# A change to a kernel

A Trainium2 kernel in raw Bass. Each change is traced through the code before it is run; then its result is given, and at the end why.

## The inputs

From the reference program:

~~~python
D_MODEL = 1024
BATCH = 1
SEQ = 256
DEPTH = 2
HEAD_DIM = 64
A_HEADS = 8
A_KV = 2
B_HEADS = 8
B_KV = 2
C_HEADS = 16
D_FF = 2816
GRID_W = 64
Q_BLOCK = 128
WINDOW = 128
NA_KH = 8
NA_KW = 16
ROPE_THETA = 10000.0
EPS = 1e-6
EVEN_IN = (A_HEADS + 2 * A_KV + B_HEADS + 2 * B_KV) * HEAD_DIM
EVEN_OUT = (A_HEADS + B_HEADS) * HEAD_DIM
ODD_IN = 3 * C_HEADS * HEAD_DIM
ODD_OUT = C_HEADS * HEAD_DIM
NEG_INF = -1e30
DEPTH_2 = 1
N_ATTN_HEADS = 8
ATTN_HEAD_DIM = 64
ATTN_WIDTH = N_ATTN_HEADS * ATTN_HEAD_DIM
N_REC_HEADS = 4
REC_HEAD_DIM = 128
REC_WIDTH = N_REC_HEADS * REC_HEAD_DIM
D_MIX = ATTN_WIDTH + REC_WIDTH
IN_COLS = 3 * ATTN_WIDTH + N_ATTN_HEADS + 4 * REC_WIDTH
CONV_WIDTH = 3
FOX_BLOCK = 128
HGRN_CHUNK = 64
LN_EPS = 1e-5
RMS_EPS = 1e-6
DEEPNORM_ALPHA = (2.0 * DEPTH_2) ** 0.25
DEEPNORM_BETA = (8.0 * DEPTH_2) ** -0.25
_drawn_inputs = setup_inputs
def setup_inputs(seed=0):
    out = dict(first_inputs(seed))
    for name, value in second_inputs(seed + 1).items():
        if name != "x":
            out[name + "_2"] = value
    return out
def setup_inputs(seed=0):
    import zlib
    import numpy as np
    out = dict(_drawn_inputs(seed))
    spreads = {}
    factors = {'a_q_norm': 6.509,
     'a_k_norm': 7.196,
     'b_sink': 8.0,
     'c_rel_bias': 3.087,
     'fox_f_bias_2': 4.666,
     'fox_norm_g_2': 3.433,
     'hgrn_norm_g_2': 6.089,
     'ln_mix_b_2': 2.846,
     'conv_b_2': 8.0,
     'ln_ffn_b_2': 2.737}
    for name, (base, spread) in spreads.items():
        noise = np.random.default_rng([zlib.crc32(name.encode()), seed]).standard_normal(out[name].shape)
        drawn = base * np.exp(spread * noise) if base else spread * noise
        out[name] = __import__('jax').numpy.asarray(drawn.astype(out[name].dtype))
    for name, factor in factors.items():
        out[name] = (out[name] * factor).astype(out[name].dtype)
    return out
~~~

## The kernel

This version passes the check below. Parts that the changes do not touch are left out, as marked.

~~~python
from contextlib import ExitStack
import numpy as np
import concourse.bass as bass
from concourse import mybir
F32 = mybir.dt.float32
F32R = mybir.dt.float32r
I32 = mybir.dt.int32
U32 = mybir.dt.uint32
ACT = mybir.ActivationFunctionType
ALU = mybir.AluOpType
AX_X = mybir.AxisListType.X
P = 128
# ... lines 13 to 15 left out
KC = DM // P
FF = 2816
UNIT = 2048
RING = 3
LOOKAHEAD = 2
FF_STEPS = FF // 256
# ... lines 22 to 34 left out
C_IDENT = 0
# ... lines 36 to 41 left out
C_N = C_LEVEL + 64 * len(LEVELS)
def constant_table():
# ... lines 44 to 75 left out
    for h in range(8):
        for part in range(2):
            t[64 * (h % 2) + 32 * part + h, C_FOX + h // 2] = 1
# ... lines 79 to 82 left out
def build(nc, io, out):
    ctx = ExitStack()
    with ctx:
# ... lines 86 to 93 left out
        raw = [sb(f"raw{n}", [P, UNIT]) for n in range(RING)]
        w_hi = [sb(f"w_hi{n}", [P, UNIT], F32R) for n in range(RING)]
        w_lo = [sb(f"w_lo{n}", [P, UNIT], F32R) for n in range(RING)]
# ... lines 97 to 103 left out
        consts = sb("consts", [P, C_N])
# ... lines 105 to 129 left out
        PS = ctx.enter_context(nc.psum_tensor("ps", [P, 8, 512], F32))
        ident = consts[:, C_IDENT:C_IDENT + P]
        def rope_tab(n, tb):
            at = C_ROPE + (n * TB + tb) * HD
            return consts[:, at:at + HD]
        win_mask = consts[:, C_WIN:C_WIN + TB * S]
        nb_mask = consts[:, C_NB:C_NB + S]
        causal_mask = consts[:, C_CAUSAL:C_CAUSAL + P + S]
        fox_pick = consts[:, C_FOX:C_FOX + 4]
        fox_col = [consts[:, C_FOX + 4 + n:C_FOX + 5 + n] for n in range(4)]
        mix_gain = consts[:, C_ROPE:C_ROPE + DM]
        wf = consts[:, C_NB:C_NB + 64].rearrange("p (k n) -> p k n", k=KC)
# ... lines 142 to 203 left out
        w_landed = [sem(f"w_landed{n}") for n in range(RING)]
        w_hi_ready = sem("w_hi_ready")
        w_lo_ready = sem("w_lo_ready")
        w_released = sem("w_released")
# ... lines 208 to 222 left out
        def split_hi(act, n, i=0):
            if isinstance(i, int) and n + 3 * i >= TOTAL_UNITS:
                return
            slot = n % RING
            act.wait_ge(w_landed[slot], 16 * i + 16 * loads(n))
            if n >= RING:
                act.wait_ge(w_released, 3 * i + (n - RING + 1))
            act.activation(w_hi[slot][:, :], raw[slot][:, :], ACT.Copy).then_inc(w_hi_ready, 1)
        def split_lo(dve, n, i=0):
            if isinstance(i, int) and n + 3 * i >= TOTAL_UNITS:
                return
            slot = n % RING
            dve.wait_ge(w_hi_ready, 3 * i + (n + 1))
            dve.tensor_tensor(w_lo[slot][:, :], raw[slot][:, :], w_hi[slot][:, :].bitcast(F32),
                              ALU.subtract).then_inc(w_lo_ready, 1)
        start_in = sem("start_in")
        start_hi = sem("start_hi")
# ... lines 240 to 250 stand in the diff
            dve.tensor_tensor(w_lo[0][:, f], raw[0][:, f], w_hi[0][:, f].bitcast(F32),
                              ALU.subtract).then_inc((start_lo, w_lo_ready)[part], 1)
        def load_start(sp, w):
            for part in range(2):
                rows = slice(part * DM // 2, (part + 1) * DM // 2)
                sp.dma_start(feat_view(raw[0])[:, 4 * part:4 * part + 4, :],
                             w[rows, 0:256].rearrange("(k p) n -> p k n", p=P)).then_inc((start_in, w_landed[0])[part], 16)
        def load_unit(sp, n, src, view, i=0):
            slot = n % RING
            if n >= RING:
                sp.wait_ge(w_lo_ready, 3 * i + (n - RING + 1))
            sp.dma_start(view(raw[slot]), src).then_inc(w_landed[slot], 16)
        def feat_view(w):
            return w[:, :].rearrange("p (k n) -> p k n", k=KC)
# ... lines 265 to 272 left out
        def load_ranges(sp, n, w, half, cols):
            slot = n % RING
            sp.wait_ge(w_lo_ready, n - RING + 1)
            for a, col in enumerate(cols):
                sp.dma_start(tok_view(raw[slot])[:, :, 256 * a:256 * a + 256],
                             w[half * 512:(half + 1) * 512, col:col + 256].rearrange("(k p) n -> p k n", p=P))\
                  .then_inc(w_landed[slot], 16)
        def down_src(w, row):
            return w[bass.ds(row, 256), :].rearrange("(k p) n -> p k n", p=P)
        def three(mm, o, ahi, alo, bhi, blo, first, last):
            mm(o, ahi, bhi, start=first, stop=False)
            mm(o, alo, bhi, start=False, stop=False)
            return mm(o, ahi, blo, start=False, stop=last)
        QUARTERS = [(0, 0), (1, 0), (0, 1), (1, 1)]
        def feat_unit(pe, n, bank, i=0, ready=None, between=None, parts=(0, 1)):
            slot = n % RING
            if 0 in parts:
                pe.wait_ge(w_lo_ready, 3 * i + (n + 1))
            for t in parts:
                if between is not None and t == 1:
                    between(pe)
                for k in range(KC):
                    if ready is not None and t == 0:
                        ready(pe, k)
                    a, b = feat_view(w_hi[slot]), feat_view(w_lo[slot])
                    last = three(pe.matmul, PS[:, bank, t * S:(t + 1) * S],
                                 a[:, k, t * P:(t + 1) * P], b[:, k, t * P:(t + 1) * P],
                                 h_hi[:, k, :], h_lo[:, k, :], k == 0, k == KC - 1)
            if 1 in parts:
                last.then_inc(w_released, 1)
        def feat_unit_first(pe, n, bank, norm):
# ... lines 304 to 306 left out
            else:
                pe.wait_ge(w_lo_ready, n + 1)
            a, b = feat_view(w_hi[slot]), feat_view(w_lo[slot])
            for half in range(2):
                if n == 0 and half == 1:
                    pe.wait_ge(w_lo_ready, 1)
                for t in range(2):
                    f = slice(t * P, (t + 1) * P)
                    for k in range(4 * half, 4 * half + 4):
                        if t == 0:
                            norm.ready(pe, k)
# ... lines 318 to 320 left out
                        last = pe.matmul(o, a[:, k, f], h_lo[:, k, :], start=False, stop=k == KC - 1,
                                         skip_group_check=True)
                    if norm.at and (half, t) == (0, 0):
                        norm.pe_turn(pe, 3)
            last.then_inc(w_released, 1)
        def wide_hi(pe, slot, t, bank, ks):
            a = feat_view(w_hi[slot])
            for k in ks:
                pe.matmul(PS[:, bank, :], a[:, k, t * P:(t + 1) * P], h_both[:, :, k, :],
                          start=k == 0, stop=False, skip_group_check=True)
        def wide_lo(pe, slot, t, bank, ks):
            b = feat_view(w_lo[slot])
            for k in ks:
                last = pe.matmul(PS[:, bank, 0:S], b[:, k, t * P:(t + 1) * P], h_hi[:, k, :],
                                 start=False, stop=k == KC - 1, skip_group_check=True)
            return last
        def wide_unit(pe, n, bank, i=0, between=None):
            slot = n % RING
            pe.wait_ge(w_hi_ready, 3 * i + (n + 1))
            for t in range(2):
                wide_hi(pe, slot, t, bank + t, range(KC))
            if between is not None:
                between(pe)
            pe.wait_ge(w_lo_ready, 3 * i + (n + 1))
            for t in range(2):
                last = wide_lo(pe, slot, t, bank + t, range(KC))
# ... lines 347 to 368 stand in the diff
            pe.wait_ge(w_lo_ready, n + 1)
            for half in range(2):
                norm.ready(pe, 4 * half)
                ks = range(4 * half, 4 * half + 4)
                for t in range(2):
                    wide_hi(pe, slot, t, t, ks)
                    last = wide_lo(pe, slot, t, t, ks)
                    if half == 0:
                        norm.pe_turn(pe, 2 + t)
            last.then_inc(w_released, 1)
        def feat_unit_halves(pe, n, bank, norm):
            slot = n % RING
            pe.wait_ge(w_lo_ready, n + 1)
            a, b = feat_view(w_hi[slot]), feat_view(w_lo[slot])
            for half in range(2):
                norm.ready(pe, 4 * half)
                for t in range(2):
                    f = slice(t * P, (t + 1) * P)
                    for k in range(4 * half, 4 * half + 4):
# ... lines 388 to 390 left out
                        last = pe.matmul(o, a[:, k, f], h_lo[:, k, :], start=False, stop=k == KC - 1,
                                         skip_group_check=True)
                    if half == 0:
                        norm.pe_turn(pe, 2 + t)
            last.then_inc(w_released, 1)
# ... lines 396 to 398 left out
        def tok_unit(pe, n, half, banks, ready=None, done=None, between=None, parts=(0, 1), src=None, off=0,
# ... lines 400 to 402 left out
            if 0 in parts:
                pe.wait_ge(w_lo_ready, n + 1)
            a, b = tok_view(w_hi[slot]), tok_view(w_lo[slot])
            for tb in parts:
                for pos, k in enumerate(order):
                    kk, at = 4 * half + k, 4 * half + pos
                    if ready is not None and tb == 0:
                        ready(pe, kk)
                    last = three(pe.matmul, PS[:, banks[tb], :],
                                 hi[:, kk - off, tb * P:(tb + 1) * P], lo[:, kk - off, tb * P:(tb + 1) * P],
                                 a[:, k, :], b[:, k, :], at == 0, at == KC - 1)
                if done is not None and tb == 0:
                    last.then_inc(done, 1)
                if between is not None and tb == 0:
                    between(pe)
            if 1 in parts:
                last.then_inc(w_released, 1)
        def tok_quarters(pe, n, banks, ready, src, pos, phase, order, done):
            slot = n % RING
            hi, lo = src
            if 0 in pos:
                pe.wait_ge(w_lo_ready, n + 1)
            a, b = tok_view(w_hi[slot]), tok_view(w_lo[slot])
            for tb in range(TB):
                for p in pos:
                    k, at = order[p], 4 * phase + p
                    if tb == 0:
                        ready(pe, 4 * phase + k)
                    last = three(pe.matmul, PS[:, banks[tb], :], hi[:, k, tb * P:(tb + 1) * P],
                                 lo[:, k, tb * P:(tb + 1) * P], a[:, k, :], b[:, k, :], at == 0, at == KC - 1)
                if tb == 0 and phase and 3 in pos:
                    last.then_inc(done, 1)
            if 3 in pos:
                last.then_inc(w_released, 1)
        def down_unit(pe, n, first, last_unit, i=0, between=None):
            hi, lo = (gu_last_hi, gu_last_lo) if last_unit else (gu_hi, gu_lo)
            slot = n % RING
            pe.wait_ge(w_lo_ready, 3 * i + (n + 1))
            a, b = down_view(w_hi[slot]), down_view(w_lo[slot])
            for q, (tb, half) in enumerate(QUARTERS):
                for k in range(2):
                    last = three(pe.matmul, PS[:, 4 + 2 * tb + half, :],
# ... lines 445 to 447 left out
                if last_unit and q < 3:
                    last.then_inc(bank_done, 1)
                    if between is not None:
                        between(pe, q)
            return last.then_inc(w_released, 1)
# ... lines 453 to 474 left out
        class LateNorm:
# ... lines 476 to 495 left out
            def pe_turn(self, pe, q):
                tb, half = QUARTERS[q]
                self.x_wait(pe, q)
                if self.banks[q] in self.banks[:q]:
                    pe.wait_ge(self.lo, 16 * self.at + 4 * self.banks.index(self.banks[q]) + 4)
                for k in range(4):
                    kk = 4 * half + k
                    m = pe.transpose(self.sums(q, k), X[:, tb, kk * P:(kk + 1) * P], ident)
                m.then_inc(self.turned, 1)
            def ready(self, pe, k):
                pe.wait_ge(self.lo, 16 * self.at + (5 + k if k < 4 else 9 + k))
            def act_square(self, act, q):
                tb, half = QUARTERS[q]
                self.x_wait(act, q)
                f = slice(half * 512, (half + 1) * 512)
                act.activation(XN[:, tb, f], X[:, tb, f], ACT.Square, scale=1.0 / 32.0,
                               accum_out=ss[:, 2 * half + tb:2 * half + tb + 1]).then_inc(self.square, 1)
            def act_hi(self, act, q):
                tb, half = QUARTERS[q]
                act.wait_ge(self.turned, 4 * self.at + q + 1)
                for k in range(4):
                    kk = 4 * half + k
                    m = act.activation(h_hi[:, kk, tb * P:(tb + 1) * P], self.sums(q, k), ACT.Copy,
# ... lines 519 to 526 left out
            def dve_lo(self, dve, q):
                tb, half = QUARTERS[q]
                dve.wait_ge(self.hi, 4 * self.at + q + 1)
                for k in range(4):
                    kk = 4 * half + k
                    at = slice(tb * P, (tb + 1) * P)
# ... lines 533 to 549 left out
            def pe_wide(self, pe):
                self.wait_rs(pe)
                for tb in range(TB):
                    m = pe.transpose(PS[:, self.wide_bank, tb * P:(tb + 1) * P], rs_tok[:, tb:tb + 1].to_broadcast([P, P]), ident)
                m.then_inc(self.wide_turned, 1)
            def act_wide(self, act):
                act.wait_ge(self.wide_turned, self.wides)
                act.activation(rs_wide[:, :], PS[:, self.wide_bank, 0:S], ACT.Copy).then_inc(self.wide_ready, 1)
# ... lines 558 to 561 left out
        class Norm:
# ... lines 563 to 570 left out
            def pe_turn(self, pe, q):
                tb, half = QUARTERS[q]
                pe.wait_ge(self.normed, self.at * 4 + q + 1)
                for k in range(4):
                    kk = 4 * half + k
                    m = pe.transpose(PS[:, self.banks[q], k * P:(k + 1) * P], self.src[:, tb, kk * P:(kk + 1) * P], ident)
                m.then_inc(self.turned, 1)
            def pe(self, pe, half=None):
                for q, tb, half in self.quarters(half):
# ... lines 580 to 582 left out
                    for k in range(4):
                        kk = 4 * half + k
                        m = pe.transpose(PS[:, self.banks[q], k * P:(k + 1) * P], self.src[:, tb, kk * P:(kk + 1) * P], ident)
                    m.then_inc(self.turned, 1)
            def ready(self, pe, k):
                if k in (0, 4):
                    pe.wait_ge(self.lo, self.at * 4 + (2 if k == 0 else 4))
            def act(self, act, half=None):
                for q, tb, half in self.quarters(half):
                    act.wait_ge(self.turned, self.at * 4 + q + 1)
                    act.activation(h_hi[:, 4 * half:4 * half + 4, tb * P:(tb + 1) * P],
                                   PS[:, self.banks[q], :].rearrange("p (k t) -> p k t", k=4), ACT.Copy)\
# ... lines 595 to 604 left out
        class Ffn:
# ... lines 606 to 625 left out
                u = self.u0
                if u:
                    load_unit(sp, u, feat_src(self.wg, 0), feat_view)
                load_unit(sp, u + 1, feat_src(self.wu, 0), feat_view)
                load_unit(sp, u + 2, feat_src(self.wg, 256), feat_view)
                load_unit(sp, u + 3, feat_src(self.wu, 256), feat_view)
                load_unit(sp, u + 4, down_src(self.wd, 0), down_view)
                with sp.Fori(0, FF_STEPS - 2) as i:
                    load_unit(sp, u + 5, feat_src(self.wg, i * 256 + 512), feat_view, i)
                    load_unit(sp, u + 6, feat_src(self.wu, i * 256 + 512), feat_view, i)
                    load_unit(sp, u + 7, down_src(self.wd, i * 256 + 256), down_view, i)
                load_unit(sp, u + 3 * FF_STEPS - 1, down_src(self.wd, FF - 256), down_view)
            def pe(self, pe, following=None):
                u = self.u0
                if self.conv:
# ... lines 641 to 647 stand in the diff
                pe.wait_ge(self.gulo_done, self.b + 1)
                down_unit(pe, u + 4, True, False)
                with pe.Fori(0, FF_STEPS - 2) as i:
                    self.up(pe, u + 5, 0, i, i + 2)
                    self.up(pe, u + 6, 1, i, i + 2)
                    pe.wait_ge(self.gulo_done, i + (self.b + 2))
                    down_unit(pe, u + 7, False, False, i)
                pe.wait_ge(self.gulo_done, self.b + FF_STEPS)
                def turns(pe, q):
                    if q:
                        following.pe_turn(pe, q - 1)
                down_unit(pe, u + 3 * FF_STEPS - 1, False, True, between=None if following is None else turns)
                if following is not None:
                    following.pe_turn(pe, 2)
            def up(self, pe, n, which, i, free, between=None):
# ... lines 663 to 665 left out
            def act_second_halves(self, act, which, at):
                act.wait_ge(w_released, self.u0 + 1 + which + at)
                o = (conv_u[:, which] if self.conv else (ffn_act, ffn_up)[which]).rearrange("p (t s) -> p t s", t=2)
                act.activation(o, PS[:, 2 * which:2 * which + 2, S:2 * S], ACT.Copy)                   .then_inc((self.gate_second, self.up_second)[which], 1)
# ... lines 670 to 697 left out
            def act_step(self, act, i, first):
# ... lines 699 to 720 left out
                last = isinstance(i, int) and i == FF_STEPS - 1
                split_first = not last
# ... lines 723 to 725 left out
                if not first and not last:
                    act.wait_ge(w_released, u + 3 * r + 5)
                hi = gu_last_hi if last else gu_hi[:, :, :]
                act.activation(hi, ffn_gu.rearrange("p (t s) -> p t s", t=2), ACT.Copy)\
# ... lines 730 to 739 left out
            def dve_step(self, dve, i, first):
# ... lines 741 to 766 left out
                last = isinstance(i, int) and i == FF_STEPS - 1
                split_first = not last
# ... lines 769 to 771 left out
                hi, lo = (gu_last_hi, gu_last_lo) if last else (gu_hi[:, :, :], gu_lo[:, :, :])
# ... lines 773 to 776 left out
            def dve(self, dve, then=None, following=None):
# ... lines 778 to 785 left out
                for q, (tb, half) in enumerate(QUARTERS):
                    if q == 3:
                        dve.wait_ge(w_released, self.u0 + 3 * FF_STEPS)
# ... lines 789 to 801 left out
        class OutProj:
            def __init__(self, name, w, ready, after, at, banks, alpha=None, src=None, passes=None):
                self.u0, self.w, self.ready, self.after, self.alpha = first_unit[name], w, ready, after, alpha
# ... lines 805 to 810 left out
            def pe(self, pe, j, following=None, parts=(0, 1)):
                half, c = divmod(j, 2)
                def turns(pe):
                    following.pe_turn(pe, 0)
                    following.pe_turn(pe, 1)
                src, off, order = (self.src, 0, (0, 1, 2, 3)) if self.passes is None else \
                    (self.passes[half][1], 0, (0, 2, 1, 3))
                tok_unit(pe, self.u0 + j, half, self.banks[c], ready=self.ready if c == 0 else None,
                         done=out_bank_done if half else None, between=None if following is None else turns,
                         parts=parts, src=src, off=off, order=order)
                if following is not None:
                    following.pe_turn(pe, 2)
            def pe_depth(self, pe, j, pos):
                phase, c = divmod(j, 2)
                hi, lo = self.passes[phase][1]
                at = slice(4 * phase, 4 * phase + 4) if phase else slice(0, 4)
                tok_quarters(pe, self.u0 + j, self.banks[c], self.ready, (hi[:, at], lo[:, at]), pos, phase,
# ... lines 828 to 830 left out
            def dve(self, dve, j, then=None, following=None, split=True):
# ... lines 832 to 836 left out
                for tb in range(TB):
                    if tb == 0:
                        dve.wait_ge(out_bank_done, self.done_before + c + 1)
                    else:
                        dve.wait_ge(w_released, self.u0 + j + 1)
# ... lines 842 to 852 left out
        class Proj:
# ... lines 854 to 893 left out
            def pe(self, pe, n, parts=(0, 1)):
# ... lines 895 to 898 left out
                ready = self.norm.ready if n < 2 and j == n else None
                def turn(pe):
                    self.norm.pe_turn(pe, 3)
# ... lines 902 to 907 left out
                elif isinstance(chunk, Proj.Feat):
                    feat_unit(pe, self.u0 + n, chunk.bank, ready=ready, parts=parts,
                              between=self.norm.pe_wide if self.feat_first and n == 1 else None)
                else:
                    tok_unit(pe, self.u0 + n, j, (chunk.bank, chunk.bank + 1), ready=ready, parts=parts,
# ... lines 913 to 917 left out
            def act(self, act, n, split=True):
# ... lines 919 to 926 left out
                if self.late and isinstance(chunk, Proj.Feat):
                    act.wait_ge(self.dve_out, c + 1)
                    act.activation(chunk.out, chunk.scaled, ACT.Copy).then_inc(self.act_out, 1)
                    return
                act.wait_ge(w_released, self.u0 + n + 1)
                if self.late:
                    self.norm.wait_rs(act)
                    for tb in range(1 if chunk.lo is None else TB):
                        m = act.activation(chunk.out[:, tb, :], src[:, tb, :], ACT.Copy, scale=rs_tok[:, tb:tb + 1])
                    m.then_inc(self.act_out, 1)
                elif chunk.lo is not None:
                    act.activation(chunk.out, src, ACT.Copy).then_inc(self.act_out, 1)
                else:
                    act.activation(chunk.out[:, 0, :], src[:, 0, :], ACT.Copy).then_inc(self.act_out, 1)
            def dve(self, dve, n, split=True):
# ... lines 942 to 946 left out
                dve.wait_ge(w_released, self.u0 + n + 1)
# ... lines 948 to 973 left out
        class Attention:
# ... lines 975 to 1047 left out
            def pe_turn(self, pe, g):
                pe.wait_ge(self.scaled, g + 1)
                self.pe_blocks(pe, g)
            def pe_blocks(self, pe, g):
# ... lines 1052 to 1056 left out
                for n, (kb, tb) in enumerate(blocks):
                    m = pe.transpose(bank[:, n * P:(n + 1) * P],
                                     self.p(g)[:, tb * S + kb * P:tb * S + (kb + 1) * P], ident)
# ... lines 1060 to 1077 left out
            def pe(self, pe, s):
                if 3 <= s <= self.n + 2:
                    self.pe_turn(pe, s - 3)
# ... lines 1081 to 1132 left out
            def act_scale(self, act, g):
                act.wait_ge(self.inverse, g + 1)
                for tb in range(TB):
                    p = self.p(g)[:, tb * S:(tb + 1) * S]
                    m = act.activation(p, p, ACT.Copy, scale=rinv[:, g, tb:tb + 1])
                m.then_inc(self.scaled, 1)
            def act_turned(self, act, g):
# ... lines 1140 to 1143 left out
                act.activation(hi[:, 0:n], bank[:, 0:n], ACT.Copy).then_inc(self.pt_hi_ready, 1)
# ... lines 1145 to 1151 left out
            def halves(self, pair):
                for a in range(2):
                    rows = slice(a * HD, (a + 1) * HD)
# ... lines 1155 to 1163 left out
            def act_out(self, act, pair):
                act.wait_ge(self.out_ready, 2 * pair + 2)
                if self.outs is not None:
                    hi, _, src = self.outs(pair)
                    act.activation(hi, src, ACT.Copy).then_inc(self.hi, 1)
                    return
                for rows, src in self.halves(pair):
                    m = act.activation(self.out_hi[rows, pair, :], src, ACT.Copy)
# ... lines 1172 to 1247 left out
            def ready(self, pe, k):
                if self.outs is not None:
                    half, c = divmod(k, 4)
                    pe.wait_ge(self.lo, 4 * half + 2 * (c % 2) + 2)
                else:
                    pe.wait_ge(self.lo, k + 1)
        class EvenTurn:
# ... lines 1255 to 1275 left out
            def unit_done(self, eng, n):
                eng.wait_ge(w_released, self.proj.u0 + n + 1)
            def act_banded_q(self, act):
                self.unit_done(act, 1)
                self.proj.norm.wait_rs(act)
                act.activation(even_q_raw[:, 1, :], PS[:, 7, :], ACT.Copy, scale=rs_tok[:, 1:2]).then_inc(self.banded_q_in, 1)
            def act_kv(self, act):
                self.unit_done(act, 3)
                for tb in range(TB):
                    act.activation(even_kv_raw[:, tb, :], PS[:, 4 + tb, :], ACT.Copy, scale=rs_tok[:, tb:tb + 1])\
                       .then_inc(self.kv_in, 1)
            def act_v(self, act):
                act.wait_ge(self.kv_in, TB)
                for twin in range(2):
                    act.activation(even_v_hi[:, :, :, twin], even_v_src, ACT.Copy).then_inc(self.v_hi, 1)
            def act_axial_q(self, act):
                self.unit_done(act, 5)
                act.wait_ge(self.rotated, 1)
                for tb in range(TB):
                    act.activation(even_q_raw[:, tb, :], PS[:, 6 + tb, :], ACT.Copy, scale=rs_tok[:, tb:tb + 1])\
# ... lines 1296 to 1303 left out
            def dve_banded_q(self, dve):
# ... lines 1305 to 1310 left out
                for half in range(2):
                    f, g = slice(32 * half, 32 * half + 32), slice(32 - 32 * half, 64 - 32 * half)
# ... lines 1313 to 1321 left out
            def pool_banded_q(self, pool):
# ... lines 1323 to 1327 left out
                for half in range(2):
                    f, g = slice(32 * half, 32 * half + 32), slice(32 - 32 * half, 64 - 32 * half)
# ... lines 1330 to 1332 left out
            def dve_banded_k(self, dve):
# ... lines 1334 to 1337 left out
                for tb in range(TB):
                    cos, sin = rope_tab(2, tb), rope_tab(3, tb)
                    dve.tensor_tensor(t1[:, tb], x[:, tb], cos.unsqueeze(1).to_broadcast([P, 2, HD]), ALU.mult)
                    for half in range(2):
                        f, g = slice(32 * half, 32 * half + 32), slice(32 - 32 * half, 64 - 32 * half)
# ... lines 1343 to 1352 left out
            def axial_products(self, eng, link, tb):
                eng.wait_ge(self.axial_q_in, tb + 1)
                t1, t2 = (z[:, tb, :].rearrange("p (h d) -> p h d", d=HD) for z in (rope_t1, rope_t2))
                for heads, x, part in ((slice(8, 10), even_kv_raw[:, tb, 0:128], 1), (slice(0, 8), even_q_raw[:, tb, :], 0)):
                    n = heads.stop - heads.start
                    x = x.rearrange("p (h d) -> p h d", d=HD)
                    cos, sin = gain_cos[:, tb, part], gain_sin[:, tb, part]
# ... lines 1360 to 1368 left out
            def tables(self, pool):
                pool.wait_ge(self.const, 32)
                for tb in range(TB):
                    for part in range(2):
                        pool.tensor_tensor(gain_cos[:, tb, part], rope_tab(0, tb), qk_gain[:, part], ALU.mult)
                        for half in range(2):
                            o, z = (y.rearrange("p (g a w) -> p g a w", a=2, w=16)[:, :, half, :]
                                    for y in (gain_sin[:, tb, part], rope_tab(1, tb)))
                            g = qk_gain[:, part].rearrange("p (g a w) -> p g a w", a=2, w=16)[:, :, 1 - half, :]
# ... lines 1378 to 1410 left out
            def pe_turn(self, pe, n):
                if n == 0:
                    pe.wait_ge(self.banded_q, 1)
                    pe.wait_ge(self.rotated, 1)
                elif n == 1:
                    pe.wait_ge(self.banded_k, 1)
                else:
                    pe.wait_ge(self.axial, TB)
                    pe.wait_ge(self.att.max_ready, 8)
                    pe.wait_ge(self.att.pt_lo_ready, 8)
                for slot in ((0, 1, 2, 3), (4,), (0, 1, 2, 3, 4))[n]:
                    bank = self.BANKS[slot // 2]
                    for tb in range(TB):
                        m = pe.transpose(PS[:, bank, (slot % 2) * S + tb * P:(slot % 2) * S + (tb + 1) * P],
                                         R[:, tb, slot * P:(slot + 1) * P], ident)
                    if slot % 2 or slot == 4:
                        m.then_inc(self.turned, 1)
            def groups(self, n):
                return [(3 * br + j, br, j) for br, j in (((0, 0), (0, 1)), ((0, 2),), ((1, 0), (1, 1), (1, 2)))[n]]
            def place(self, br, j):
                w = 2 if j < 2 else 1
                src = PS[:, self.BANKS[j], 0:w * S].rearrange("p (a s) -> p a s", a=w)
                at = slice(5 * br + 2 * j, 5 * br + 2 * j + w)
                return QK_hi[:, at, :], even_lo(at), src
            def act_turn(self, act, n):
                for at, br, j in self.groups(n):
                    hi, _, src = self.place(br, j)
                    act.wait_ge(self.turned, at + 1)
                    act.activation(hi, src, ACT.Copy).then_inc(self.act_read, 1)
# ... lines 1440 to 1457 left out
        def stats_of(dve, ready):
            def stats(q, tb, half):
                dve.wait_ge(ready, q + 1)
                dve.bn_stats(bn[:, tb, half, :], X[:, tb, half * 512:(half + 1) * 512]).then_inc(stats_done, 1)
            return stats
        def layer_norm(dve, at, g, b, rows_in, done, norm=None):
# ... lines 1464 to 1470 left out
            for tb, half in QUARTERS:
                f = slice(half * 512, (half + 1) * 512)
# ... lines 1473 to 1477 left out
        class FinalNorms:
# ... lines 1479 to 1486 left out
            def stats_of(self, dve, g_norm, rows_in):
                def stats(q, tb, half):
                    f = slice(half * 512, (half + 1) * 512)
# ... lines 1490 to 1495 left out
            def dve(self, dve, g, b, done, norm):
# ... lines 1497 to 1504 left out
                for tb, half in QUARTERS:
                    f = slice(half * 512, (half + 1) * 512)
# ... lines 1507 to 1513 left out
        class FoxGates:
# ... lines 1515 to 1529 left out
            def pool_load(self, pool):
                pool.wait_ge(bias_masked, 1)
                pool.dma_start(wf, io["w_in_2"][0, :, FA:FA + 8].rearrange("(k p) n -> p k n", p=P)).then_inc(self.wf_in, 16)
            def pool_zero(self, pool):
                pool.wait_ge(w_released, first_unit["ffn2_1"])
# ... lines 1535 to 1537 left out
            def act_wf(self, act):
                act.wait_ge(self.wf_in, 16)
                act.wait_ge(self.wf_zero, 1)
                act.activation(self.groups(wf_hi), self.source(), ACT.Copy).then_inc(self.wf_hi, 1)
# ... lines 1542 to 1546 left out
            def pe_gates(self, pe):
                pe.wait_ge(self.wf_lo, 1)
                n_emb.ready(pe, 4)
# ... lines 1550 to 1567 left out
            def pe_bias(self, pe, j, o):
                for tb, at in enumerate((0, S)):
                    n = (tb + 1) * P
                    for a in range(2):
                        rows = slice(64 * a, 64 * a + 40)
                        pe.matmul(o[a][:, at:at + n], fox_query[rows, tb * P:(tb + 1) * P], fox_key[rows, j, 0:n],
                                  start=tb == 0, stop=False, skip_group_check=True)
        class Recurrence:
# ... lines 1576 to 1617 left out
            def act_gates(self, act, fox, part):
                self.proj.wait_read(act, part + 1)
                f = slice(2 * part, 2 * part + 2)
                alink(act, act.activation(hg_d[:, f], hg_f[:, f], ACT.Abs))
                if part == 0:
# ... lines 1623 to 1650 left out
            def dve_diag(self, dve):
                dve.wait_ge(self.diag_done, 1)
                dve.wait_ge(self.read_done, 1)
                eye = ident.unsqueeze(1).to_broadcast([P, 4, P]).bitcast(U32)
# ... lines 1655 to 1723 left out
            def dve_level_read(self, dve, n):
# ... lines 1725 to 1729 left out
                mask = consts[:, C_LEVEL + 64 * n:C_LEVEL + 64 * (n + 1)].bitcast(U32)\
# ... lines 1731 to 1809 left out
        n_ffn1_0 = LateNorm(0, first_unit["ffn1_0"] + 1, 0, wides=1, **after_out)
# ... lines 1811 to 1825 left out
        def even_slot(g, slot, tokens):
            base = (g % 2) * HD
            return (QK_hi[base:base + HD, slot, tokens],
                    even_lo(slice(slot, slot + 1))[base:base + HD, 0, tokens])
        def even_q(g, tb):
            return even_slot(g, 5 * (g // 8) + (g % 8) // 2, slice(tb * P, (tb + 1) * P))
        def even_k(g):
            return even_slot(g, 5 * (g // 8) + 4, slice(0, S))
        def even_v(g, kb):
            return [z[:, 2 * kb + 1 - g // 8, g % 2].rearrange("p w d -> p (w d)") for z in (even_v_hi, even_v_lo)]
        def even_outs(pair):
            rows = slice((pair % 2) * HD, (pair % 2 + 1) * HD)
            hi, lo = (banded_hi, banded_lo) if pair < 4 else (h_hi[:, 4:8], h_lo[:, 4:8])
            c = (pair % 4) // 2
            at = slice(c, c + 3, 2)
# ... lines 1841 to 1844 left out
        def odd_slot(g, slot, tokens):
            rows = slice((g % 2) * HD, (g % 2 + 1) * HD)
            return QK_hi[rows, slot, tokens], odd_lo(slice(slot, slot + 1))[rows, 0, tokens]
        def fox_part(g, slot, lo, tokens):
            rows = slice((g % 2) * HD, (g % 2 + 1) * HD)
# ... lines 1850 to 1856 left out
        att_odd = Attention("att_odd", 16,
                            lambda g, tb: odd_slot(g, g // 2, slice(tb * P, (tb + 1) * P)),
                            lambda g: odd_slot(g, 8 + g // 2, slice(0, S)),
# ... lines 1860 to 1862 left out
        att_fox = Attention("att_fox", 8,
                            lambda g, tb: fox_part(g, 0, fox_q_lo, slice(tb * P, (tb + 1) * P)),
                            lambda g: fox_part(g, 4, fox_k_lo, slice(0, S)),
# ... lines 1866 to 1868 left out
        even_in = Proj("even_in", io["even_w_in"][0], n_mix_0,
                       [Tok(768, 6, 0, None), Tok(512, 4, 0, None, ranges=(512, 1280)), Tok(0, 6, 0, None)])
        even_turn = EvenTurn(even_in, att_even)
        def odd_qk(first, j, bank, free):
            at = slice(first + 2 * j, first + 2 * j + 2)
            return Feat((first // 8) * DM + j * 256, bank, free, QK_hi[:, at, :], odd_lo(at), odd_scaled(at))
        def odd_v(c, bank, free):
            f = slice(c * 512, (c + 1) * 512)
            return Tok(2 * DM + c * 512, bank, free, V_hi[:, :, f], odd_v_lo[:, :, f])
        odd_in = Proj("odd_in", io["odd_w_qkv"][0], n_mix_1,
                      [odd_qk(0, 0, 6, 0), odd_qk(8, 0, 7, 0), odd_qk(0, 1, 6, 1), odd_qk(8, 1, 7, 2), odd_v(0, 4, 0),
                       odd_qk(0, 2, 6, 3), odd_qk(8, 2, 7, 4), odd_v(1, 6, (6, 7)), odd_qk(0, 3, 6, 8), odd_qk(8, 3, 7, 8)])
        def rec_feat(col, j, bank, free, slot, lo=None):
            at = slice(slot + 2 * j, slot + 2 * j + 2)
# ... lines 1883 to 1885 left out
        rec_in = Proj("rec_in", io["w_in_2"][0], n_emb,
# ... lines 1887 to 1894 left out
        ffn1_0 = Ffn(0, "ffn1_0", io["ffn1_w_gate"][0], io["ffn1_w_up"][0], io["ffn1_w_down"][0], n_ffn1_0, n_mix_0.x_ready)
        even_out = OutProj("even_out", io["even_w_out"][0], att_even.ready, n_ffn2_0.x_ready, 0, ((6, 7), (5, 1)),
                           passes=((1, (banded_hi, banded_lo)), (0, (h_hi, h_lo))))
        ffn2_0 = Ffn(1, "ffn2_0", io["ffn2_w_gate"][0], io["ffn2_w_up"][0], io["ffn2_w_down"][0], n_ffn2_0, n_ffn1_1.x_ready)
        ffn1_1 = Ffn(2, "ffn1_1", io["ffn1_w_gate"][1], io["ffn1_w_up"][1], io["ffn1_w_down"][1], n_ffn1_1, n_mix_1.x_ready)
        odd_out = OutProj("odd_out", io["odd_w_out"][0], att_odd.ready, n_ffn2_1.x_ready, 1, ((6, 7), (0, 1)),
                          src=(QK_hi[:, 0:KC, :], T_r))
        ffn2_1 = Ffn(3, "ffn2_1", io["ffn2_w_gate"][1], io["ffn2_w_up"][1], io["ffn2_w_down"][1], n_ffn2_1, final_x)
        rec_proj = OutProj("rec_out", io["w_o_2"][0], n_gated.ready, mixed_x, 2, ((4, 5), (6, 7)), alpha=ALPHA)
        w_up = io["w_up_2"][0]
        conv_ffn = Ffn(4, "conv_ffn", w_up[:, 0:FF], w_up[:, FF:2 * FF], io["w_down_2"][0], n_conv, conv_x, conv=True)
        def start_fill(pe, count):
            for n in range(count):
                pe.transpose(PS[:, 7, 0:P], ident, ident)
# ... lines 1909 to 1951 left out
        ident_in = sem("ident_in")
        rows_in = sem("rows_in")
        rows_turned = sem("rows_turned")
        cols_ready = sem("cols_ready")
        sink_in = sem("sink_in")
        bias_in = sem("bias_in")
        bias_masked = sem("bias_masked")
        vec_in = sem("vec_in")
        vec2_in = sem("vec2_in")
        vec3_in = sem("vec3_in")
        out_stored = sem("out_stored")
        g_rows_in = sem("g_rows_in")
        g_turned = sem("g_turned")
        g_ready = sem("g_ready")
        g_rows = pt_sb[0:6 * KC, 1, 0, 0:P]
        conv_rows = pt_sb[0:44, 0, :, :].rearrange("p a b -> p (a b)").rearrange("p (a n) -> p a n", a=4)
# ... lines 1968 to 1976 stand in the diff
            even_in.sp(sp)
            even_out.sp(sp)
            ffn2_0.sp(sp)
            ffn1_1.sp(sp)
            odd_in.sp(sp)
            odd_out.sp(sp)
            ffn2_1.sp(sp)
            rec_in.sp(sp)
            rec_proj.sp(sp)
            conv_ffn.sp(sp)
            for q, (tb, half) in enumerate(QUARTERS):
                sp.wait_ge(out_x, q + 1)
                f = slice(half * 512, (half + 1) * 512)
                sp.dma_start(out[0, tb * P:(tb + 1) * P, f], X[:, tb, f]).then_inc(out_stored, 16)
            sp.wait_ge(out_stored, 16 * 4)
        @block.gpsimd
        def _(pool):
            def load_rel(part):
                for b in range(2):
                    src = bass.AP(tensor=io["c_rel_bias"].tensor, offset=8 * part * REL_H * REL_W + (5 - b) * REL_W - 48,
# ... lines 1997 to 2002 stand in the diff
            pool.dma_start(conv_rows[:, 3, :], io["conv_b_2"][0].rearrange("(k n) -> k n", n=P)).then_inc(rows_in, 16)
            pool.dma_start(sink[:, :], io["b_sink"][0].partition_broadcast(P)).then_inc(sink_in, 16)
            pool.memset(no_mask, 0.0).then_inc(even_turn.zeroed, 1)
            pool.memset(fbias[:, :], 0.0).then_inc(fox.zeroed, 1)
            pool.wait_ge(fox.zeroed, 1)
            for g in range(4):
                pool.dma_start(fbias[32 * g:32 * g + 8, :], io["fox_f_bias_2"][0].rearrange("(h a) -> h a", a=1))\
                    .then_inc(fox.bias_in, 16)
            pool.dma_start(qk_gain[:, 0], io["a_q_norm"][0].partition_broadcast(P)).then_inc(even_turn.const, 16)
            pool.dma_start(qk_gain[:, 1], io["a_k_norm"][0].partition_broadcast(P)).then_inc(even_turn.const, 16)
            pool.wait_ge(consts_in, 16)
            even_turn.tables(pool)
            for what, n in EVEN_GPSIMD:
                if what == "banded_q1":
# ... lines 2017 to 2026 left out
            pool.wait_ge(w_released, even_out.u0 + 2)
            pool.dma_start(mix_gain[:, 0:512], io["fox_norm_g_2"][0].partition_broadcast(P)).then_inc(gain_in, 16)
            pool.dma_start(mix_gain[:, 512:1024], io["hgrn_norm_g_2"][0].partition_broadcast(P)).then_inc(gain_in, 16)
            for part in range(2):
                if part:
                    load_rel(part)
                pool.wait_ge(bias_in, 16 * 2 * (part + 1))
                plink(pool, pool.tensor_scalar(rel_rows[:, :], rel_rows[:, :], 8.0, None, ALU.mult))
                for h in range(8):
                    for tb in range(TB):
                        row = rel_rows[:, REL_N * h + 2 * REL_W * (1 - tb):REL_N * (h + 1)]
                        row = bass.AP(tensor=row.tensor, offset=row.offset, ap=[list(row.ap[0]), [REL_W, 4], [1, GRID_W]])
                        m = pool.tensor_tensor(bias[:, 8 * part + h, tb, :].rearrange("p (a k) -> p a k", a=4), row,
                                               nb_mask.rearrange("p (a k) -> p a k", a=4), ALU.add)
                if part == 0:
# ... lines 2042 to 2051 left out
            pool.dma_start(rowvec[:, 0, :], io["final_norm"].partition_broadcast(P)).then_inc(vec_in, 16)
            pool.dma_start(rowvec[:, 1, :], io["ln_emb_g_2"].partition_broadcast(P)).then_inc(vec_in, 16)
            pool.dma_start(V[:, 0, :], io["ln_emb_b_2"].partition_broadcast(P)).then_inc(vec_in, 16)
# ... lines 2055 to 2058 left out
            pool.dma_start(rowvec[:, 1, :], io["ln_mix_b_2"][0].partition_broadcast(P)).then_inc(vec2_in, 16)
            rec_out.pool(pool)
            pool.wait_ge(att_fox.out_ready, 8)
            pool.dma_start(rowvec[:, 0, :], io["ln_mix_g_2"][0].partition_broadcast(P)).then_inc(vec2_in, 16)
            pool.wait_ge(n_conv.normed, 3 * 4)
            pool.dma_start(rowvec[:, 0, :], io["ln_ffn_g_2"][0].partition_broadcast(P)).then_inc(vec3_in, 16)
            pool.dma_start(rowvec[:, 1, :], io["ln_ffn_b_2"][0].partition_broadcast(P)).then_inc(vec3_in, 16)
            pool.wait_ge(vec3_in, 32)
        @block.scalar
        def _(act):
            for n, name in enumerate(("ffn1_norm", "mix_norm", "ffn2_norm")):
                act.dma_start(g_rows[16 * n:16 * (n + 1), :], io[name].rearrange("l (k p) -> (l k) p", p=P))\
                    .then_inc(g_rows_in, 16)
            act.wait_ge(ident_in, 16)
            act.activation(mv[:, :, 0], ident[:, 0:2], ACT.Copy)
            act.wait_ge(g_ready, 1)
# ... lines 2075 to 2081 stand in the diff
            ffn1_0.act(act)
            n_mix_0.act(act)
            act.wait_ge(sink_in, 16)
            for what, n in EVEN_SCALAR:
                if what == "split_hi":
                    split_hi(act, even_in.u0 + n)
                elif what == "banded_q1":
                    even_turn.act_banded_q(act)
                elif what == "kv":
                    even_turn.act_kv(act)
                elif what == "v":
                    even_turn.act_v(act)
                elif what == "axial_in":
                    even_turn.act_axial_q(act)
                elif what == "squares":
# ... lines 2097 to 2152 left out
        def _(dve):
# ... lines 2154 to 2156 left out
            for part in range(2):
                n_ffn1_0.dve_lo(dve, 2 * part)
                n_ffn1_0.dve_lo(dve, 2 * part + 1)
                split_lo_start(dve, part)
            split_lo(dve, 1)
            n_ffn1_0.dve_rs(dve)
# ... lines 2163 to 2232 left out
                    att_fox.dve_pair(dve, what, n)
                elif what == "fox_out":
                    rec_out.dve_fox(dve)
                elif what == "rec_sums":
                    rec_out.dve_sums(dve)
                elif what == "rec_out":
                    rec_out.dve(dve)
                elif what == "gated":
                    n_gated.dve(dve, half=n)
                elif what == "rec_proj":
                    rec_proj.dve(dve, n, stats_of(dve, mixed_x))
            layer_norm(dve, 1, rowvec[:, 0, :], rowvec[:, 1, :], vec2_in, n_conv.normed, n_conv)
            conv_ffn.dve(dve, stats_of(dve, conv_x))
            layer_norm(dve, 2, rowvec[:, 0, :], rowvec[:, 1, :], vec3_in, out_x)
# ... lines 2247 to 2258 stand in the diff
                    even_turn.pe_unit_ready(pe, n)
                    even_in.pe(pe, n, parts=(0, 1) if what == "unit" else (0,))
                elif what == "second":
                    even_in.pe(pe, n, parts=(1,))
                elif what == "rows":
                    pe.wait_ge(rows_in, 16 * 2)
                    for a in range(4):
                        m = pe.transpose(PS[:, 2, 44 * a:44 * (a + 1)], conv_rows[:, a, :],
                                         consts[0:44, C_IDENT:C_IDENT + 44])
                    m.then_inc(rows_turned, 1)
                elif what == "rope_turn":
                    even_turn.pe_turn(pe, n)
                elif what in ("scores", "turn", "values"):
                    if what == "scores":
# ... lines 2273 to 2306 left out
            n_emb.pe_turn(pe, 0)
            n_emb.pe_turn(pe, 1)
# ... lines 2309 to 2345 left out
            n_conv.pe_turn(pe, 0)
            n_conv.pe_turn(pe, 1)
# ... lines 2348 to 2353 left out
def kernel(**inputs):
# ... lines 2355 to 2359 left out
    arrays, io = {}, {}
    for name in _INS + ["consts"]:
        if name == "consts":
# ... lines 2363 to 2368 left out
        io[name] = nc.dram_tensor(f"in_{name}_dram", a.shape, _mybir.dt.from_np(a.dtype), kind="ExternalInput").ap()
    out = nc.dram_tensor("out_0_dram", (1, S, DM), F32, kind="ExternalOutput").ap()
    build(nc, io, out)
    r = _run(nc, [arrays], core_ids=[0])
    return r.results[0]["out_0_dram"]
~~~

## The check

Each version is built for the chip and then run in the instruction-level simulator with its race detector on. The run must end, and the outputs must be finite and agree with the reference within bounds. A version can fail by a data race, a semaphore race, a deadlock, NaN or inf, wrong values, a read of memory that it has not written, or a refusal by the build. The simulator fills memory that was never written with NaN and refuses most reads of bytes that still belong to an earlier tile. The race detector takes semaphore waits and drains, with what follows from them, as order. Queue order serves between TensorE's matmuls and transposes, except in the row-tile case below; on another engine it does not order a compute instruction's write after an earlier compute instruction's read, whatever the distance. It also counts as data races, when nothing orders them, two engines on one PSUM bank and 32-partition quadrant, reads included; two matmuls from different row tiles of one tiling mode into one bank and quadrant; and two Pool instructions in which different Q7 cores both read or both write the same 16 partitions, the cores being counted from each operand's start partition. A wait on an engine's compute instruction covers its earlier compute instructions. Most reads of SBUF or PSUM bytes last written under another tensor's name are refused, padding included.

## Change 1, to the kernel above

~~~diff
--- before.py
+++ after.py
@@ -240,11 +240,12 @@
         start_lo = sem("start_lo")
         def split_hi_start(act, part):
             f = slice(part * UNIT // 2, (part + 1) * UNIT // 2)
-            if part == 0:
-                act.wait_ge(start_in, 16)
-            else:
-                act.wait_ge(w_landed[0], 16)
-            act.activation(w_hi[0][:, f], raw[0][:, f], ACT.Copy).then_inc((start_hi, w_hi_ready)[part], 1)
+            act.wait_ge(start_in, 16)
+            act.activation(w_hi[0][:, f], raw[0][:, f], ACT.Copy).then_inc(start_hi, 1)
+        def split_hi_start_pool(pool, part):
+            f = slice(part * UNIT // 2, (part + 1) * UNIT // 2)
+            pool.wait_ge(w_landed[0], 16)
+            pool.tensor_copy(w_hi[0][:, f], raw[0][:, f]).then_inc(w_hi_ready, 1)
         def split_lo_start(dve, part):
             f = slice(part * UNIT // 2, (part + 1) * UNIT // 2)
             dve.wait_ge((start_hi, w_hi_ready)[part], 1)
@@ -347,22 +348,29 @@
             last.then_inc(w_released, 1)
         def wide_unit_first(pe, n, norm):
             slot = n % RING
-            if n == 0:
-                pe.wait_ge(start_lo, 1)
-            else:
-                pe.wait_ge(w_lo_ready, n + 1)
+            pe.wait_ge(w_lo_ready, n + 1)
             for half in range(2):
-                if n == 0 and half == 1:
-                    pe.wait_ge(w_lo_ready, 1)
                 ks = range(4 * half, 4 * half + 4)
                 for k in ks:
                     norm.ready(pe, k)
                     wide_hi(pe, slot, 0, 0, (k,))
                 wide_lo(pe, slot, 0, 0, ks)
-                if norm.at and half == 0:
+                if half == 0:
                     norm.pe_turn(pe, 3)
                 wide_hi(pe, slot, 1, 1, ks)
                 last = wide_lo(pe, slot, 1, 1, ks)
+            last.then_inc(w_released, 1)
+        def wide_unit_start(pe, norm):
+            for half in range(2):
+                ks = range(4 * half, 4 * half + 4)
+                pe.wait_ge((start_hi, w_hi_ready)[half], 1)
+                for k in ks:
+                    norm.ready(pe, k)
+                    wide_hi(pe, 0, 0, 0, (k,))
+                wide_hi(pe, 0, 1, 1, ks)
+                pe.wait_ge((start_lo, w_lo_ready)[half], 1)
+                for t in range(2):
+                    last = wide_lo(pe, 0, t, t, ks)
             last.then_inc(w_released, 1)
         def wide_unit_halves(pe, n, norm):
             slot = n % RING
@@ -641,7 +649,10 @@
                     wide_unit_halves(pe, u, self.norm)
                     self.up(pe, u + 1, 1, 0, None)
                 else:
-                    wide_unit_first(pe, u, self.norm)
+                    if u == 0:
+                        wide_unit_start(pe, self.norm)
+                    else:
+                        wide_unit_first(pe, u, self.norm)
                     self.up(pe, u + 1, 1, 0, None, between=self.norm.pe_wide)
                 self.up(pe, u + 2, 0, 0, 1)
                 self.up(pe, u + 3, 1, 0, 1)
@@ -1968,9 +1979,10 @@
         block = ctx.enter_context(nc.Block())
         @block.sync
         def _(sp):
-            sp.dma_start(ident, io["consts"][:, 0:P]).then_inc(ident_in, 16)
             for half in range(2):
                 f = slice(half * 512, (half + 1) * 512)
+                if half == 1:
+                    sp.dma_start(ident, io["consts"][:, 0:P]).then_inc(ident_in, 16)
                 sp.dma_start(X[:, :, f], io["x"][0, :, f].rearrange("(t p) n -> p t n", p=P)).then_inc(x_in[half], 16)
             load_start(sp, io["ffn1_w_gate"][0])
             ffn1_0.sp(sp)
@@ -1997,6 +2009,7 @@
                                   ap=[[1, GRID_W], [REL_H * REL_W, 8], [1, REL_N]])
                     pool.dma_start(rel_rows[b * GRID_W:(b + 1) * GRID_W, :].rearrange("p (h n) -> p h n", h=8), src)\
                         .then_inc(bias_in, 16)
+            split_hi_start_pool(pool, 1)
             pool.wait_ge(w_lo_ready, 4)
             pool.dma_start(consts[:, P:], io["consts"][:, P:C_N]).then_inc(consts_in, 16)
             pool.dma_start(conv_rows[:, 0:3, :], io["conv_w_2"][0].rearrange("a (k n) -> k a n", n=P)).then_inc(rows_in, 16)
@@ -2075,7 +2088,8 @@
             for part in range(2):
                 n_ffn1_0.act_hi(act, 2 * part)
                 n_ffn1_0.act_hi(act, 2 * part + 1)
-                split_hi_start(act, part)
+                if part == 0:
+                    split_hi_start(act, part)
             split_hi(act, 1)
             for q in range(4):
                 n_ffn1_0.act_square(act, q)
@@ -2247,12 +2261,13 @@
         @block.tensor
         def _(pe):
             pe.wait_ge(ident_in, 16)
+            for q in range(2):
+                n_ffn1_0.pe_turn(pe, q)
             pe.wait_ge(g_rows_in, 16 * 3)
             pe.transpose(PS[:, 6, 0:6 * KC], g_rows, consts[0:6 * KC, C_IDENT:C_IDENT + 6 * KC]).then_inc(g_turned, 1)
-            start_fill(pe, 12)
-            for q in range(4):
+            for q in range(2, 4):
                 n_ffn1_0.pe_turn(pe, q)
-            start_fill(pe, 16)
+            start_fill(pe, 14)
             ffn1_0.pe(pe, following=n_mix_0)
             for what, n in EVEN_TENSOR:
                 if what in ("unit", "first"):
~~~

### Trace

1. The hunks, in order.
- `split_hi_start` now waits `start_in` and signals `start_hi` only. New `split_hi_start_pool` copies `raw[0]` to `w_hi[0]` on Pool and signals `w_hi_ready`.
- `wide_unit_first` loses its `n == 0` waits and `norm.at` test. New `wide_unit_start` reads `w_hi[0]`, `w_lo[0]`, `h_both` and `h_hi` into banks 0 and 1, waiting on `start_hi`, `w_hi_ready`, `start_lo` and `w_lo_ready`.
- `Ffn.pe` chooses the start form for `u == 0`.
- SP: the `ident` load moves after the first half of `X`.
- Pool: the copy for part 1 goes in before `pool.wait_ge(w_lo_ready, 4)`.
- ACT: only part 0 is split on ACT; `split_hi(act, 1)` follows as before.
- PE: turns 0 and 1 come before the `g_rows` transpose into bank 6; the fills into bank 7 become one of 14.

2. The bytes of the split. `UNIT` is 2048, so part 0 is columns 0:1024 and part 1 is 1024:2048. `load_start` signals `start_in` for chunks 0..3 and `w_landed[0]` for chunks 4..7, at 256 columns each, so the halves match those columns. ACT waits `start_in` for the first and Pool waits `w_landed[0]` at 16 for the second. The second load of slot 0 is unit 3, gated by `sp.wait_ge(w_lo_ready, 3 * i + (n - RING + 1))`, that is 1. `w_landed[0]` therefore stands at 16 in the meantime. `raw[0]` is written before it is read.

3. Is the Pool instruction legal? `pool.tensor_copy(w_hi[0][:, f], raw[0][:, f])` has both operands in SBUF, 128 partitions and 4-byte elements. The Trainium skill's GPSIMD page lists `tensor_copy` among that engine's operations; only PSUM is out of its reach. The F32R output is the same tile that the ACT copy fills. Nothing printed refuses it.

4. Who increments `w_hi_ready`? The increments printed are the Pool copy for unit 0 part 1 and `split_hi`, whose last line is `act.activation(...).then_inc(w_hi_ready, 1)`. Before the change, unit 0's part 1 and unit 1 were both on ACT, in queue order, so count 1 always meant unit 0. Now the first comes from Pool and the second from ACT. Can ACT's arrive first?

5. ACT's path to the unit 1 increment. ACT runs `act_hi` for q = 0 and 1, `split_hi_start(act, 0)`, `act_hi` for q = 2 and 3, then `split_hi(act, 1)`. With n = 1 and slot 1 it waits `w_landed[1]` for its load; `if n >= RING` is false, so no release is waited for. `act_hi` waits `self.turned` at q + 1, raised by PE transposes. PE runs `pe_turn` 0 to 3 before `ffn1_0.pe`, and these wait on `x_wait` and perhaps `self.lo`. `self.lo` can come from DVE's `dve_lo`, which stands before `split_lo_start(dve, 1)` for every q. `start_hi` comes from ACT itself. No printed link in this chain needs the Pool copy.

6. Could the DMAs supply the order? Unit 0's second half and unit 1 have separate semaphores, `w_landed[0]` and `w_landed[1]`. The Trainium skill's DMA page says completion is not FIFO per issuing engine. Even with both landed, Pool's copy and ACT's activation run on independent engines. Pool also has earlier work: the end of `load_rel` is just ahead and the remaining start of that queue is left out. Neither direction holds ACT back for Pool.

7. Which waits does this touch? `split_lo_start(dve, 1)` waits `(start_hi, w_hi_ready)[part], 1`, so count 1 of `w_hi_ready`. `wide_unit_start` at half 1 also waits `w_hi_ready` at 1. If ACT's unit 1 increment comes first, the value is 1 while Pool may still be writing `w_hi[0][:, 1024:2048]`. DVE would then read that half in `raw - w_hi`, and PE would read it in `wide_hi` for k = 4..7. The wait can be met by either of two unordered increments. That is a semaphore race, with a possible data race behind it.

8. Does a later wait cure it? `split_lo(dve, 1)` waits for 2, and `wide_unit` for n = 1 waits `w_hi_ready` at 2. Unit 2 is also under `RING`, so `split_hi` for it carries no release wait, and where it is called is in omitted lines. The uncertain wait at 1 is met earlier and remains regardless.

9. `wide_unit_start` otherwise. Half 0 waits `start_hi`, runs tile 0 chunk by chunk with `norm.ready`, then tile 1 over the same chunks, waits `start_lo`, then adds the low products. `start=k == 0` occurs once in bank 0 and once in bank 1; later matmuls accumulate. Half 1 ends with `stop` at k = 7, and `last.then_inc(w_released, 1)` fires once. DVE alone makes the first `w_lo_ready`, after `start_lo`, so the accumulation and count are sound given correct operands.

10. `wide_unit_first` without the `norm.at` test. It is reached for `u != 0` only, where the wait is `n + 1`. `n_ffn1_0` is built with position 0 and unit 0 now goes elsewhere; its four turns are issued up front, so no turn is doubled. Whether every other norm reaching it has a nonzero `at` depends on construction lines left out, so this settles no failure.

11. The moved `ident`. PE still begins with `ident_in` at 16, and ACT waits for it before reading `ident`. The load waits for nothing, so it cannot block. Could turns 0 and 1 now starve `g_ready`? They wait for the two `X` halves through `x_wait`, loaded without a dependency; a `lo` wait needs a repeated bank, and the bank list is left out. The `g_rows` transpose follows before turns 2 and 3. Whether bank 6 is among the turned banks is also in omitted lines, so no finding is made there.

12. Weighing. The certain fault is the ownership of `w_hi_ready`: the Pool increment for unit 0 and the ACT increment for unit 1 have no order, and two engines wait for value 1. The ambiguity exists on every schedule. The stale read of `w_hi[0]` happens only where ACT wins, and ACT's extra turns and a full 2048-column copy make Pool the likelier winner. The forecast is a report on the semaphore first, ahead of a data race on the upper half of `w_hi[0]`.

Verdict before the run: it fails with a semaphore race (chance of passing: 6 in 100).

### Result

The version failed with a semaphore race.

~~~text
SemaphoreRace: Activation (I-617) increments semaphore 103:w_hi_ready from 1 to 2 and is not ordered after PE (I-3797)'s wait for it >= 1, which can be met by Pool (I-396) (incremented it to 1) and also by this update: on hardware the wait may pass after either.
~~~

## Why change 1 failed

Another version passed the same check. Against the failing version:

~~~diff
--- before.py
+++ after.py
@@ -2090,6 +2090,7 @@
                 n_ffn1_0.act_hi(act, 2 * part + 1)
                 if part == 0:
                     split_hi_start(act, part)
+            act.wait_ge(w_hi_ready, 1)
             split_hi(act, 1)
             for q in range(4):
                 n_ffn1_0.act_square(act, q)
~~~

The message matches the printed lines. The change moves unit 0's second half to Pool: `pool.tensor_copy(w_hi[0][:, f], raw[0][:, f]).then_inc(w_hi_ready, 1)`. Unit 1 stays on ACT, in `split_hi(act, 1)`, which increments the same semaphore. ACT waits there only for `w_landed[1]`; with n = 1 the `w_released` wait is skipped. Nothing printed places its increment after Pool's.

`wide_unit_start` waits for `w_hi_ready` at 1 in half 1, likely the reported PE wait; `split_lo_start(dve, 1)` also waits for 1. The run had Pool first (to 1), then ACT (1 to 2), and ACT was not ordered after PE's wait. In the other order ACT's increment alone satisfies the wait. In the kernel before the change both increments stood in ACT's queue, which the Trainium skill calls strict FIFO.

The deciding rule, drawn from the message: a wait must not be one that either of two increments with no order between them can satisfy.

The repair's `act.wait_ge(w_hi_ready, 1)` before `split_hi(act, 1)` makes ACT increment only after Pool, so reaching 1 always means Pool's copy is done. It is a cure. By the code a chip could be harmed: with ACT first, DVE and PE could read `w_hi[0][:, 1024:2048]` before Pool wrote it (not run).

The trace in hindsight. The forecast was right, by the true cause; steps 4 to 7 decided it. Step 2's "therefore stands at 16 in the meantime" is false in the failing version: if ACT's increment comes first, DVE's part 1 may run, raise `w_lo_ready` to 1 and release unit 3's load into slot 0, so `w_landed[0]` can reach 32 before Pool's copy (not run). Step 12's "Pool the likelier winner" was a guess; the reported run did have Pool first, which proves no order. Step 6's "Pool also has earlier work" is false by the printed lines: the lines just ahead only define `load_rel`, and the copy is the first instruction of the Pool block. Step 11's "the two `X` halves" is also wrong: by `QUARTERS`, turns 0 and 1 both read half 0 of `X`. Neither of these two slips bears on the cause.

The result settles the doubt of step 6, that the DMAs might supply the order. Steps 10 and 11 left doubts on norm and bank lists in omitted lines. The repaired version has the same lines and passed in the simulator.

To carry over. When one of several increments of a counting semaphore moves to another engine, check that the later increments are ordered after it, or after the waits that count it. Queue order on the first engine may have been all that gave each count its meaning.
